# A change to a kernel

A Trainium2 kernel in Tile. Each change is traced through the code before it is run; then its result is given, and at the end why.

## The inputs

From the reference program:

~~~python
D_MODEL = 1024
BATCH = 1
SEQ = 1024
DEPTH = 2
DEC_BATCH = 8
DEC_SEQ = 8
PAST_LEN = 8192
PAGE_SIZE = 128
N_MIXERS = 2
N_A_LAYERS = (DEPTH + 1) // 2
N_B_LAYERS = DEPTH // 2
D_RNN = D_MODEL
RG_BLOCKS = 16
RG_BW = D_RNN // RG_BLOCKS
CONV_W = 4
RG_C = 8.0
GLA_HEADS = 4
GLA_DK = D_MODEL // 2
GLA_DV = D_MODEL
GLA_HK = GLA_DK // GLA_HEADS
GLA_HV = GLA_DV // GLA_HEADS
GLA_RANK = 16
GLA_TAU = 16.0
GLA_CHUNK = 64
GLA_IN = 2 * GLA_DK + 2 * GLA_DV + GLA_RANK
N_MEM = 256
XA_HEADS = 4
XA_HD = D_MODEL // XA_HEADS
D_FF = 4 * D_MODEL
EPS = 1e-6
kernel_name = "hybrid_rglru_gla_memxattn_step"
~~~

The reference program's inputs, by name, type and shape:

~~~text
x_prompt: float32 [1, 1024, 1024]
x_sample: float32 [8, 8, 1024]
mem_prompt: float32 [1, 256, 1024]
state_rglru_h: float32 [1, 8, 1024]
state_rglru_conv: float32 [1, 8, 3, 1024]
state_gla_S: float32 [1, 8, 4, 128, 256]
cache_mem_k: float32 [2, 8, 256, 4, 256]
cache_mem_v: float32 [2, 8, 256, 4, 256]
norm_mix_g: float32 [2, 1024]
norm_xa_g: float32 [2, 1024]
norm_mem_g: float32 [2, 1024]
norm_mlp_g: float32 [2, 1024]
final_norm_g: float32 [1024]
rg_w_in: float32 [1, 1024, 2048]
rg_conv_w: float32 [1, 4, 1024]
rg_conv_b: float32 [1, 1024]
rg_w_a: float32 [1, 16, 64, 64]
rg_b_a: float32 [1, 1024]
rg_w_x: float32 [1, 16, 64, 64]
rg_b_x: float32 [1, 1024]
rg_lambda: float32 [1, 1024]
rg_w_out: float32 [1, 1024, 1024]
gla_w_in: float32 [1, 1024, 3088]
gla_w_a2: float32 [1, 16, 512]
gla_b_a: float32 [1, 512]
gla_norm_g: float32 [1, 256]
gla_w_out: float32 [1, 1024, 1024]
xa_wq: float32 [2, 1024, 1024]
xa_wk: float32 [2, 1024, 1024]
xa_wv: float32 [2, 1024, 1024]
xa_wo: float32 [2, 1024, 1024]
mlp_w1: float32 [2, 1024, 4096]
mlp_w2: float32 [2, 4096, 1024]
~~~

## The kernel

This version passes the check below. Parts that the changes do not touch are left out, as marked.

~~~python
import types
from contextlib import ExitStack
import concourse.bass as bass
import concourse.tile as tile
from concourse import mybir
from concourse.masks import make_identity
F32 = mybir.dt.float32
R32 = mybir.dt.float32r
U8 = mybir.dt.uint8
AF = mybir.ActivationFunctionType
OP = mybir.AluOpType
AX = mybir.AxisListType
# ... lines 13 to 23 stand in the diff
V_N = 51
UNITS = {"kv": 32, "rg": 24, "xa": 16, "ml": 64, "gl": 32}
def f32(ap):
    return ap.bitcast(F32)
def strided(ap, dims):
    return bass.AP(tensor=ap.tensor, offset=ap.offset, ap=[list(ap.ap[0])] + [list(d) for d in dims])
class Step:
    def __init__(self, tc, a, ctx):
# ... lines 32 to 36 left out
        self.hp = pool("hidden")
# ... lines 38 to 51 left out
    def pa(self):
        return self.ps("pa", 2)
    def pb(self):
        return self.ps("pb", 3)
    def pm(self):
        return self.ps("pm", 3)
    def small(self, tag, cols, bufs=4):
        return self.sp.tile([128, cols], F32, name=tag, tag=tag, bufs=bufs)
    def new_phase(self, name, more_raw=0):
        self.more_raw = more_raw
        self.phase_end += UNITS[name[:2]]
        if self.phase_stack is not None:
            self.phase_stack.close()
        self.phase_stack = ExitStack()
        self.ph = self.phase_stack.enter_context(self.tc.tile_pool(name=name, bufs=1))
    def t(self, tag, shape, dtype=F32, bufs=1):
        return self.ph.tile(shape, dtype, name=tag, tag=tag, bufs=bufs)
    def mm3(self, out, lh, ll, rh, rl, first, last):
        mm = self.nc.tensor.matmul
        mm(out, lh, rh, start=first, stop=False)
        mm(out, lh, rl, start=False, stop=False)
        mm(out, ll, rh, start=False, stop=last)
# ... lines 74 to 156 left out
    def get(self):
        out = []
        self.pump()
        for _ in range(2):
            n = self.n_get
            assert n in self.ready, (n, self.n_split, self.n_load)
            hi, lo = self.ready.pop(n)
            out.append((n, hi, lo))
            self.n_get += 1
        return out
# ... lines 167 to 170 left out
    def tick(self):
        due, rest = [], []
        for n, fn in self.defq:
            (due if n <= 1 else rest).append((n - 1, fn))
        self.defq = rest
        for _, fn in due:
            fn()
    def after(self, n, fn):
        self.defq.append((n, fn))
    def pop(self):
        if self.pend:
            self.pend.pop(0)()
            self.tick()
# ... lines 184 to 191 left out
    def gemm_in(self, us, c, banks=None):
# ... lines 193 to 204 left out
    def gemm_tok(self, us, c, t0, tw, out):
        for half, (_, hi, lo) in enumerate(us):
            hv, lv = (t.rearrange("p (k m) -> p k m", k=4) for t in (hi, lo))
            for kk in range(4):
                k = half * 4 + kk
                xs = slice(t0, t0 + tw)
                mm = self.nc.tensor.matmul
# ... lines 212 to 214 left out
    def gemm_out(self, us, hT, c, norm=None, last=False):
        nc, w = self.nc, WID[c]
        hh, hl = hT
        per = 512 // w
# ... lines 219 to 230 left out
        if last:
            self.free(us)
        if norm is not None:
            self.norm_end(c, norm)
    def queue_out(self, us, hT, c, norm):
        self.pend.append(lambda: self.gemm_out(us, hT, c, norm, c == NC - 1))
    def hidden(self):
        hh = self.hp.tile([128, 2, MAXW], R32, name="hh", tag="hh", bufs=2)
        hl = self.hp.tile([128, 2, MAXW], R32, name="hl", tag="hl", bufs=2)
        return hh, hl
    def norm_tile(self, c, m, norm):
        nc, w = self.nc, WID[c]
        x = self.x[c][:, m, :]
        if m == 0:
            self.acc[c] = self.sp.tile([128, MAXW], F32, name="acc", tag="acc", bufs=2)
            nc.scalar.activation(self.acc[c][:, :w], x, AF.Square)
        else:
            sq = self.sp.tile([128, MAXW], F32, name="sq", tag="sq", bufs=2)
# ... lines 249 to 253 left out
        else:
            nc.scalar.activation(self.xh[c][:, m, :], x, AF.Copy, scale=g)
            nc.vector.scalar_tensor_tensor(self.xl[c][:, m, :], x, g, f32(self.xh[c][:, m, :]),
                                           op0=OP.mult, op1=OP.subtract)
# ... lines 258 to 260 left out
    def inv_rms(self, out, ms, rows, cols):
        nc = self.nc
        t = self.small("irms", 4)
        r, cs = out[:rows], slice(0, cols)
        nc.scalar.activation(t[:rows, cs], ms, AF.Ln, bias=self.eps[:rows, :])
        nc.scalar.activation(r, t[:rows, cs], AF.Exp, scale=-0.5)
        u = self.small("irms2", 4)
        nc.vector.scalar_tensor_tensor(u[:rows, cs], ms, EPS, r, op0=OP.add, op1=OP.mult)
        nc.vector.tensor_mul(u[:rows, cs], u[:rows, cs], r)
        nc.vector.tensor_scalar(u[:rows, cs], u[:rows, cs], -0.5, 1.5, op0=OP.mult, op1=OP.add)
        nc.vector.tensor_mul(r, r, u[:rows, cs])
    def rstd_sum(self, c, norm):
        nc = self.nc
# ... lines 274 to 283 stand in the diff
        p = self.pm()
        for j, t0, tw in TILES[c]:
            nc.tensor.transpose(p[:, t0:t0 + tw], self.rtok[:tw, j:j + 1].to_broadcast([tw, 128]), self.ident[:tw, :tw])
        nc.scalar.copy(self.rstd[c], p[:, :w])
# ... lines 288 to 290 left out
    def finish(self, c):
        nc, w = self.nc, WID[c]
        for m in range(NK):
            x = self.x[c][:, m, :]
            (nc.vector if m % 4 else nc.gpsimd).tensor_mul(x, x, self.rstd[c])
            if m % 4 == 3:
                nc.sync.dma_start(self.a.yT[:, m - 3:m + 1, COL[c]:COL[c] + w], self.x[c][:, m - 3:m + 1, :])
# ... lines 298 to 302 left out
    def consts(self):
        nc, a, cp = self.nc, self.a, self.cp
        self.ident = cp.tile([128, 128], F32, name="ident")
        make_identity(nc, self.ident)
# ... lines 307 to 310 left out
        self.rtok = cp.tile([128, 9], F32, name="rtok")
# ... lines 312 to 314 left out
        self.x = [self.xp.tile([128, NK, WID[c]], F32, name=f"x{c}") for c in range(NC)]
        self.xh = [self.xp.tile([128, NK, WID[c]], R32, name=f"xh{c}") for c in range(NC)]
        self.xl = [self.xp.tile([128, NK, WID[c]], R32, name=f"xl{c}") for c in range(NC)]
        self.rstd = [self.xp.tile([128, WID[c]], F32, name=f"rstd{c}") for c in range(NC)]
        self.acc = [None] * NC
    def mem_kv(self):
        nc, a = self.nc, self.a
        self.new_phase("kv", 2)
# ... lines 323 to 326 left out
        hi = [self.t("mh", [128, NK, 256], R32), self.xh[NC - 1]]
        lo = [self.t("ml", [128, NK, 256], R32), self.xl[NC - 1]]
        def parts(l, k):
# ... lines 330 to 352 left out
        tiles = [(c, m) for c in range(NC) for m in range(NK)]
# ... lines 354 to 364 left out
        for l in range(2):
            for is_v in range(2):
                for h in range(4):
                    us = self.get()
# ... lines 369 to 372 left out
                    for half, (_, wh, wl) in enumerate(us):
                        hv, lv = (t.rearrange("p (k m) -> p k m", k=4) for t in (wh, wl))
                        for m in range(2):
                            sl = slice(m * 128, m * 128 + 128)
                            for kk in range(4):
# ... lines 378 to 380 left out
                                if is_v:
                                    mm = nc.tensor.matmul
# ... lines 383 to 398 left out
                    if l == 0:
                        parts(1, n - 1)
                    fill(2)
                    self.tick()
        fill(NK, NC)
    def load_x(self, c):
        nc, a = self.nc, self.a
        for m in range(0, NK, 4):
            nc.sync.dma_start(self.x[c][:, m:m + 4, :], a.xT[:, m:m + 4, COL[c]:COL[c] + WID[c]])
    def rg_consts(self):
# ... lines 409 to 412 left out
        self.hl_prev = t("hlprev")
        nc.scalar.activation(e, lam, AF.Abs)
        nc.scalar.activation(e, e, AF.Exp, scale=-1.0)
        nc.vector.tensor_scalar(s, e, 2.0, None, op0=OP.add)
        nc.vector.reciprocal(s, s)
        nc.vector.tensor_mul(s, s, e)
        nc.vector.tensor_mul(s2, s, s)
        nc.vector.tensor_scalar(p, s2, 1.0 / 17.0, None, op0=OP.mult)
        for n in (15.0, 13.0, 11.0, 9.0, 7.0, 5.0, 3.0):
            nc.vector.scalar_tensor_tensor(p, p, 1.0 / n, s2, op0=OP.add, op1=OP.mult)
        nc.vector.scalar_tensor_tensor(p, p, 1.0, s, op0=OP.add, op1=OP.mult)
        nc.vector.tensor_scalar(s, lam, -1.0, 0.0, op0=OP.mult, op1=OP.max)
        nc.vector.scalar_tensor_tensor(p, p, 2.0, s, op0=OP.mult, op1=OP.add)
        nc.vector.tensor_scalar(self.m8, p, -8.0, None, op0=OP.mult)
        nc.vector.tensor_scalar(self.p8, p, 8.0, None, op0=OP.mult)
        nc.vector.tensor_scalar(self.m16, p, -16.0, None, op0=OP.mult)
    def rg_gate_w(self, g):
        nc, a = self.nc, self.a
        hi = self.t("gwh", [128, 2, 2, 128], R32)
        lo = self.t("gwl", [128, 2, 2, 128], R32)
        for f in range(2):
            raw = self.sp.tile([128, MAXW], F32, name="gw", tag="sq", bufs=2)
            w = raw[:, :256].rearrange("p (q j) -> p q j", q=2)
            nc.gpsimd.memset(raw[:, :256], 0.0)
            for q, src in enumerate((a.rg_w_a[0], a.rg_w_x[0])):
                for s in range(2):
                    nc.sync.dma_start(w[s * 64:s * 64 + 64, q, s * 64:s * 64 + 64], src[4 * g + 2 * f + s])
            nc.scalar.copy(hi[:, f], w)
            nc.vector.tensor_sub(lo[:, f], w, f32(hi[:, f]))
# ... lines 442 to 448 stand in the diff
        def Y(us, us_o, g, c):
            p = self.gemm_in(us, c)
# ... lines 451 to 457 stand in the diff
            if (g, c) == (3, NC - 1):
                self.table(gelu)
            nc.vector.tensor_mul(z, z, xc.pop(c)[:, :, :w])
            hT = self.hidden()
            nc.scalar.copy(hT[0][:, :, :w], z)
            nc.vector.tensor_sub(hT[1][:, :, :w], z, f32(hT[0][:, :, :w]))
            self.queue_out(us_o, hT, c, next_norm if g == 3 else None)
        def X(us, g, c):
            self.need(c, V_MIX)
            p = self.gemm_in(us, c)
# ... lines 468 to 488 stand in the diff
                    parts.append((lambda j, sv=sv: sv[:, :, j:j + 8], xc[c][:, f, 256:320].rearrange("p (b t) -> p b t", b=8)))
                    nc.gpsimd.tensor_copy(self.stage[:, ff, 0:24].rearrange("p (b j) -> p b j", b=8), sv[:, :, 8:11])
                    nc.gpsimd.tensor_copy(self.stage[:, ff, 24:27], s[:, 256:259])
                todo.append((ff, parts))
            for ff, parts in todo:
                for src, dst in parts:
                    nc.vector.tensor_scalar(dst, src(0), self.vec[:, ff, V_CW:V_CW + 1], self.vec[:, ff, V_CB:V_CB + 1],
                                            op0=OP.mult, op1=OP.add)
                    for j in range(1, 4):
                        nc.vector.scalar_tensor_tensor(dst, src(j), self.vec[:, ff, V_CW + j:V_CW + j + 1], dst,
                                                       op0=OP.mult, op1=OP.add)
            ch = self.t("xch", [128, 2, MAXW], R32, 1)
            cl = self.t("xcl", [128, 2, MAXW], R32, 1)
            nc.scalar.copy(ch[:, :, :w], xc[c][:, :, :w])
            nc.vector.tensor_sub(cl[:, :, :w], xc[c][:, :, :w], f32(ch[:, :, :w]))
            xcs[c] = (ch, cl)
        def G(gw, g, c):
            w = WID[c]
            gh, gl = gw
            ch, cl = xcs.pop(c)
            h = xc[c][:, :, :w]
            r, i, e = (self.t(n, [128, 2, MAXW])[:, :, :w] for n in ("rt", "it", "et"))
            for f in range(2):
                for d, q, v in ((r, 0, V_BA), (i, 1, V_BX)):
                    p = self.pm()
                    self.mm3(p[:, :w], gh[:, f, q, :], gl[:, f, q, :], ch[:, f, :w], cl[:, f, :w], True, True)
                    nc.scalar.activation(d[:, f], p[:, :w], AF.Sigmoid, bias=self.vec[:, 2 * g + f, v:v + 1])
            nc.vector.tensor_mul(i, i, h)
            for f in range(2):
                sc = slice(2 * g + f, 2 * g + f + 1)
# ... lines 519 to 525 stand in the diff
            nc.vector.tensor_mul(i, i, r)
            if c == NC - 1:
                tmp = self.small("h0t", 16, 2).rearrange("p (f b) -> p f b", f=2)
                first = lambda t: t[:, :, 256:320].rearrange("p f (b t) -> p f b t", b=8)[:, :, :, 0]
                nc.vector.tensor_mul(tmp, first(e), self.vec[:, 2 * g:2 * g + 2, V_H0:V_H0 + 8])
                nc.vector.tensor_add(first(i), first(i), tmp)
                nc.vector.memset(first(e), 0.0)
            for f in range(2):
                ff = 2 * g + f
# ... lines 535 to 541 stand in the diff
                nc.gpsimd.tensor_copy(st[:, :, 27:35], h[:, :, 256:320].rearrange("p f (b t) -> p f b t", b=8)[:, :, :, 7])
        for g in range(4):
            us_x = self.get()
            us_o = []
            X(us_x, g, 0)
            gw = self.rg_gate_w(g)
            self.tick()
# ... lines 549 to 574 stand in the diff
        nc = self.nc
        norm = V_MLP + l
        self.new_phase(f"mlp{l}", 1)
        self.wide_out = True
        for g in range(16):
# ... lines 580 to 583 left out
            for c in range(NC):
                w = WID[c]
                self.need(c, norm)
                if ua is None:
                    ua = self.get()
# ... lines 589 to 592 left out
                hh, hl = self.hidden()
                r = self.t("r", [128, 2, MAXW], F32, 2)[:, :, :w]
                for f in range(2):
                    nc.vector.scalar_tensor_tensor(r[:, f], p[f][:, :w], 0.0, self.rstd[c], op0=OP.max, op1=OP.mult)
                nc.scalar.activation(r, r, AF.Square)
                nc.scalar.copy(hh[:, :, :w], r)
                nc.vector.tensor_sub(hl[:, :, :w], r, f32(hh[:, :, :w]))
                self.tick()
                self.pop()
                if c == 0:
                    ub = self.get()
                self.queue_out(ub, (hh, hl), c, next_norm if g == 15 else None)
# ... lines 605 to 611 stand in the diff
        def split(ch, cl, src):
# ... lines 613 to 619 stand in the diff
            raw = load(src)
            hi = self.t(tag + "h", [128, 2, 256], R32)
            lo = self.t(tag + "l", [128, 2, 256], R32)
            split(hi, lo, raw)
            return hi, lo
        def Q(h, c):
            if c == 0:
                st["uq"] = self.get()
            p = self.gemm_in(st["uq"], c)
# ... lines 629 to 683 stand in the diff
            for dt in range(2):
# ... lines 685 to 692 stand in the diff
        def vals4(h, o):
            return [load(a.cache_v[l, o * 4 + i, h]) for i in range(4)]
        def dot4(out, o, lhs, rhs):
# ... lines 696 to 699 left out
        def turn(src):
            p = self.pm()
            for s in range(2):
                for o in range(2):
                    nc.tensor.transpose(p[:, s * 256 + o * 128:s * 256 + o * 128 + 128], src[:, o, s * 128:s * 128 + 128],
                                        self.ident)
            return p.rearrange("p (s o c) -> p s o c", s=2, o=2)
        def sample_s(h, o, k4):
            if o == 0:
# ... lines 709 to 715 stand in the diff
            p = turn(P)
            pt = self.t("pt", [128, 2, 2, 128])
            nc.scalar.copy(pt, p)
# ... lines 719 to 726 stand in the diff
                split(view(hT[0]), view(hT[1]), p[:, s].rearrange("p o (i c) -> p o i c", i=4)[:, :, :, 0:8])
        items = [(h, c) for h in range(4) for c in range(NC)]
        st["k"] = load_split(a.mem_kT[l, 0], "k")
        self.need(0, norm)
        Q(0, 0)
        self.tick()
        self.pop()
        scores(0, 0)
        for n, (h, c) in enumerate(items):
# ... lines 736 to 742 left out
            if nxt:
                self.need(nxt[1], norm)
                Q(*nxt)
                self.tick()
            p_trans(h, c)
            if tail:
# ... lines 749 to 751 left out
                P = sample_p(h)
            else:
                self.pop()
            hT = p_v(h, c)
# ... lines 756 to 759 left out
            if tail:
                sample_v(h, P, hT)
                self.pop()
            if uo is None:
                uo = self.get()
            self.queue_out(uo, hT, c, next_norm if h == 3 else None)
    def gla(self, next_norm):
        nc, a = self.nc, self.a
        norm = V_MIX + 1
        self.new_phase("gla")
# ... lines 770 to 777 stand in the diff
        nc.gpsimd.affine_select(tri, ones, pattern=[[1, 128]], compare_op=OP.is_ge, fill=0.0, base=0, channel_multiplier=-1)
        nc.gpsimd.memset(tri[0:64, 64:128], 0.0)
        pmask = self.t("pmask", [128, 128], U8)
        nc.gpsimd.tensor_copy(pmask, tri)
# ... lines 782 to 795 stand in the diff
        awr = self.t("tt", [128, MAXW], F32, 2)[:, :128].rearrange("p (k m) -> p k m", k=NK)
        nc.sync.dma_start(awr, w_in[:, 3072:3088].rearrange("(k p) m -> p k m", p=128))
        awp = self.t("gs", [128, 256], R32, 3).rearrange("p (k m) -> p k m", k=NK)
        nc.scalar.copy(awp[:, :, 0:16], awr)
        nc.vector.tensor_sub(awp[:, :, 16:32], awr, f32(awp[:, :, 0:16]))
        vo = [self.t(f"vo{j}", [128, 256]) for j in range(9)]
        aT, Z, S, s0s = {}, {}, {}, {}
        ss = self.t("oss", [128, 9])
        ro = self.t("oro", [128, 9])
        ntok = self.t("ntok", [128, 9])
        def a_lo(c):
            w = WID[c]
            p = self.pm()
# ... lines 809 to 813 left out
            aT[c] = self.sp.tile([128, MAXW], F32, name="aT", tag=tag, bufs=2)[:32, :w]
            nc.vector.tensor_mul(aT[c], p[:32, :w], self.rstd[c][:32, :])
        def z_chain(h, c):
            w = WID[c]
            if c == 0:
                Z["w"] = wa2 = self.t("wa2", [32, 128], F32, 1)
                for i in range(2):
                    nc.sync.dma_start(wa2[i * 16:i * 16 + 16, :], a.gla_w_a2[0, :, h * 128:h * 128 + 128])
            wa2 = Z["w"]
            p = self.pm()
# ... lines 824 to 841 stand in the diff
                nc.scalar.activation(eg[:, g0:g0 + n], bv[:, :, L - 1], AF.Exp, scale=1.0 / 16.0)
            nc.scalar.activation(e[0][:, :w], bc, AF.Exp, scale=1.0 / 16.0)
            nc.scalar.activation(e[1][:, :w], bc, AF.Exp, scale=-1.0 / 16.0)
            nc.scalar.activation(e[2][:, :w], d[:, :w], AF.Exp, scale=1.0 / 16.0)
            Z[c] = (*e, eg)
        def V(us, h, c):
            for j, t0, tw in TILES[c]:
                p = self.pa()
                self.gemm_tok(us, c, t0, tw, p[:tw, :256])
                self.need_rstd(c, norm)
                nc.scalar.activation(vo[j][:tw, :], p[:tw, :256], AF.Copy, scale=self.rtok[:tw, j:j + 1])
            if c == NC - 1:
                self.free(us)
        def QK(us, h, c):
            w = WID[c]
            p = self.gemm_in(us, c, self.pb)
            if c == NC - 1:
                self.free(us)
            qi, ki, ke, _ = Z[c]
            t = self.t("tt", [128, MAXW], F32, 2)[:, :w]
            nc.vector.scalar_tensor_tensor(t, p[0][:, :w], 128.0 ** -0.5, self.rstd[c], op0=OP.mult, op1=OP.mult)
            nc.vector.tensor_mul(qi[:, :w], qi[:, :w], t)
            t = self.t("tt", [128, MAXW], F32, 2)[:, :w]
            nc.vector.tensor_mul(t, p[1][:, :w], self.rstd[c])
            nc.vector.tensor_mul(ki[:, :w], ki[:, :w], t)
            nc.vector.tensor_mul(ke[:, :w], ke[:, :w], t)
        def core_a(h, c):
            qi, ki, ke, _ = Z[c]
            pk, p = self.pm(), self.pm()
            kT = self.t("kT", [128, 3, 128], F32, 1)
            for i, (j, t0, tw) in enumerate(TILES[c]):
                nc.tensor.transpose(pk[:tw, i * 128:i * 128 + 128], ke[:, t0:t0 + tw], self.ident)
            for i, (j, t0, tw) in enumerate(TILES[c]):
# ... lines 875 to 881 stand in the diff
            return kT
        def o_done(j, tw, p):
# ... lines 884 to 900 stand in the diff
                    n = 2 * i + s
# ... lines 902 to 915 stand in the diff
                    s0 = s0s.pop(b)
                    km = self.t("km", [64, 2, 128], F32, 2)
                    nc.vector.tensor_mul(km, kT[:64, 2:3, :].to_broadcast([64, 2, 128]),
                                         blk[:, b:b + 2, None].to_broadcast([64, 2, 128]))
                    p = self.pm()
                    for i in range(2):
                        g = (b + i) // 4 * 32
                        nc.tensor.matmul(po[g:g + 32, :256], qm[:, b + i, :], s0[:, i, :], start=False, stop=(b + i) % 4 == 3)
                        nc.tensor.matmul(p[:, i * 256:i * 256 + 256], km[:, i, :], vo[8][:64, :], start=True, stop=True)
                    for i in range(2):
                        nc.vector.scalar_tensor_tensor(s0[:, i, :], s0[:, i, :], eg[:, 4 + b + i:5 + b + i],
                                                       p[:, i * 256:i * 256 + 256], op0=OP.mult, op1=OP.add)
                    nc.gpsimd.dma_start(a.S_sample[0, b:b + 2, h].rearrange("b k v -> k b v"), s0)
                o_done(8, 64, po)
        def G(us, h, c):
            out = []
            for j, t0, tw in TILES[c]:
                p = self.pa()
                self.gemm_tok(us, c, t0, tw, p[:tw, :256])
                gs = self.t("gs", [128, 256], F32, 3)
                nc.scalar.activation(gs[:tw], p[:tw, :256], AF.Exp, scale=ntok[:tw, j:j + 1])
                nc.scalar.activation(gs[:tw], gs[:tw], AF.Ln, bias=1.0)
                nc.scalar.activation(gs[:tw], gs[:tw], AF.Exp, scale=-1.0)
                nc.vector.scalar_tensor_tensor(gs[:tw], p[:tw, :256], self.rtok[:tw, j:j + 1], gs[:tw], op0=OP.mult, op1=OP.mult)
                out.append(gs)
            if c == NC - 1:
                self.free(us)
# ... lines 943 to 950 stand in the diff
            for gs, (j, t0, tw) in zip(gss, TILES[c]):
                nc.vector.scalar_tensor_tensor(vo[j][:tw], vo[j][:tw], ro[:tw, j:j + 1], gs[:tw], op0=OP.mult, op1=OP.mult)
        def T(us_o, h, c):
            w = WID[c]
            hT = self.hidden()
            for dt in range(2):
                p = self.pm()
                for j, t0, tw in TILES[c]:
                    nc.tensor.transpose(p[:, t0:t0 + tw], vo[j][:tw, dt * 128:dt * 128 + 128], self.ident[:tw, :tw])
                gn = self.vec[:, dt, V_GN:V_GN + 1]
                nc.scalar.activation(hT[0][:, dt, :w], p[:, :w], AF.Copy, scale=gn)
                nc.vector.scalar_tensor_tensor(hT[1][:, dt, :w], p[:, :w], gn, f32(hT[0][:, dt, :w]),
                                               op0=OP.mult, op1=OP.subtract)
            self.queue_out(us_o, hT, c, next_norm if h == 3 else None)
        for h in range(4):
            us = self.get()
            for c in range(NC):
                self.need(c, norm)
                V(us, h, c)
                self.tick()
                self.pop()
            if h == 0:
                for c in range(NC):
                    a_lo(c)
                nc.vector.tensor_scalar(ntok[:, 0:8], self.rtok[:, 0:8], -1.0, None, op0=OP.mult)
                nc.vector.tensor_scalar(ntok[:64, 8:9], self.rtok[:64, 8:9], -1.0, None, op0=OP.mult)
            S["cur"] = self.t("S", [128, 256], F32, 2)
            nc.gpsimd.memset(S["cur"], 0.0)
            z_chain(h, 0)
# ... lines 980 to 994 stand in the diff
                    uo.extend(self.get())
                    self.pop()
                gss = G(ug, h, c)
# ... lines 998 to 1007 stand in the diff
                    T(uo, h, c - 1)
            self.pop()
            T(uo, h, NC - 1)
    def run(self):
# ... lines 1012 to 1015 left out
        self.rg(V_XA)
# ... lines 1017 to 1021 left out
        while self.pend:
            self.pop()
        while self.defq:
            self.tick()
# ... lines 1026 to 1064 left out
    for name, shape in _OUTS:
# ... lines 1066 to 1076 left out
~~~

## The check

Each version is built for the chip and then run in the instruction-level simulator with its race detector on. The run must end, and the outputs must be finite and agree with the reference within bounds. A version can fail by a data race, a semaphore race, a deadlock, NaN or inf, wrong values, a read of memory that it has not written, or a refusal by the build. The simulator fills memory that was never written with NaN and refuses most reads of bytes that still belong to an earlier tile. Tile gives a tile its slot at its first write; tiles of one tag take their slots in the order in which the code first writes them, while other ready work may be reordered; a deadlock over slots is found when the kernel is built. The race detector takes semaphore waits and drains, with what follows from them, as order. Queue order serves between TensorE's matmuls and transposes, except in the row-tile case below; on another engine it does not order a compute instruction's write after an earlier compute instruction's read, whatever the distance. It also counts as data races, when nothing orders them, two engines on one PSUM bank and 32-partition quadrant, reads included; two matmuls from different row tiles of one tiling mode into one bank and quadrant; and two Pool instructions in which different Q7 cores both read or both write the same 16 partitions, the cores being counted from each operand's start partition. A wait on an engine's compute instruction covers its earlier compute instructions. Most reads of SBUF or PSUM bytes last written under another tensor's name are refused, padding included.

## Change 1, to the kernel above

~~~diff
--- before.py
+++ after.py
@@ -13,11 +13,13 @@
 D = 1024
 NK = D // 128
 EPS = 1e-6
-COL = [0, 256, 512, 768]
-WID = [256, 256, 256, 320]
+COL = [0, 384, 768]
+WID = [384, 384, 320]
+PRO = [384, 384, 256]
 NC = len(COL)
-TILES = [[(0, 0, 128), (1, 128, 128)], [(2, 0, 128), (3, 128, 128)], [(4, 0, 128), (5, 128, 128)],
+TILES = [[(0, 0, 128), (1, 128, 128), (2, 256, 128)], [(3, 0, 128), (4, 128, 128), (5, 256, 128)],
          [(6, 0, 128), (7, 128, 128), (8, 256, 64)]]
+PTILES = [[t for t in ts if t[2] == 128] for ts in TILES]
 MAXW = max(WID)
 V_MIX, V_XA, V_MEM, V_MLP, V_FIN = 0, 2, 4, 6, 8
 V_CW, V_CB, V_BA, V_BX, V_LAM, V_H0, V_CS, V_GB, V_GN = 9, 13, 14, 15, 16, 17, 25, 49, 50
@@ -274,10 +276,10 @@
         p = self.pm()
         for i, (j, t0, tw) in enumerate(TILES[c]):
             nc.tensor.matmul(p[:tw, i:i + 1], self.acc[c][:, t0:t0 + tw], self.ones, start=True, stop=True)
-        j0 = TILES[c][0][0]
-        self.inv_rms(self.rtok[:, j0:j0 + 2], p[:, 0:2], 128, 2)
+        j0, n = TILES[c][0][0], len(PTILES[c])
+        self.inv_rms(self.rtok[:, j0:j0 + n], p[:, 0:n], 128, n)
         if c == NC - 1:
-            self.inv_rms(self.rtok[:, 8:9], p[:64, 2:3], 64, 1)
+            self.inv_rms(self.rtok[:, 8:9], p[:64, n:n + 1], 64, 1)
         self.after(1, lambda: self.rstd_row(c, norm))
     def rstd_row(self, c, norm):
         nc, w = self.nc, WID[c]
@@ -442,7 +444,7 @@
         return hi, lo
     def rg(self, next_norm):
         nc, a = self.nc, self.a
-        self.new_phase("rg", 1)
+        self.new_phase("rg")
         halo = self.t("halo", [128, 2, 3])
         self.stage = self.t("stage", [128, NK, 36])
         xc, xcs = {}, {}
@@ -451,7 +453,7 @@
             if c == NC - 1:
                 self.free(us)
             w = WID[c]
-            z = self.t("gy", [128, 2, MAXW], F32, 2)[:, :, :w]
+            z = self.t("gy", [128, 2, MAXW])[:, :, :w]
             for f in range(2):
                 nc.vector.tensor_mul(z[:, f], p[f][:, :w], self.rstd[c])
             gelu = nc.scalar.activation(z, z, AF.Gelu_apprx_tanh)
@@ -468,21 +470,21 @@
             self.need_rstd(c, V_MIX)
             if c == NC - 1:
                 self.free(us)
-            w = WID[c]
-            xc[c] = self.t("xc", [128, 2, MAXW], F32, 3)
+            w, pw = WID[c], PRO[c]
+            xc[c] = self.t("xc", [128, 2, MAXW], F32, 2)
             todo = []
             for f in range(2):
                 ff = 2 * g + f
-                s = self.t("xs", [128, 3 + 256 + 88], F32, 2)
+                s = self.t("xs", [128, 3 + MAXW], F32, 2)
                 if c == 0:
                     nc.vector.memset(s[:, 0:3], 0.0)
                 else:
                     nc.gpsimd.tensor_copy(s[:, 0:3], halo[:, f, :])
-                nc.vector.tensor_mul(s[:, 3:259], p[f][:, :256], self.rstd[c][:, :256])
-                nc.gpsimd.tensor_copy(halo[:, f, :], s[:, 256:259])
-                parts = [(lambda j, s=s: s[:, j:j + 256], xc[c][:, f, :256])]
+                nc.vector.tensor_mul(s[:, 3:3 + pw], p[f][:, :pw], self.rstd[c][:, :pw])
+                nc.gpsimd.tensor_copy(halo[:, f, :], s[:, pw:pw + 3])
+                parts = [(lambda j, s=s: s[:, j:j + pw], xc[c][:, f, :pw])]
                 if c == NC - 1:
-                    sv = s[:, 259:].rearrange("p (b t) -> p b t", b=8)
+                    sv = s[:, 259:347].rearrange("p (b t) -> p b t", b=8)
                     nc.gpsimd.tensor_copy(sv[:, :, 0:3], self.vec[:, ff, V_CS:V_CS + 24].rearrange("p (b j) -> p b j", b=8))
                     nc.vector.tensor_mul(sv[:, :, 3:11], p[f][:, 256:320].rearrange("p (b t) -> p b t", b=8),
                                          self.rstd[c][:, 256:320].rearrange("p (b t) -> p b t", b=8))
@@ -519,7 +521,7 @@
                 nc.scalar.activation(e[:, f], r[:, f], AF.Exp, scale=self.m8[:, sc])
                 nc.scalar.activation(r[:, f], r[:, f], AF.Tanh, scale=self.p8[:, sc])
             for f in range(2):
-                q = self.t("q", [128, MAXW])[:, :w]
+                q = self.t("xs", [128, 3 + MAXW], F32, 2)[:, :w]
                 nc.scalar.activation(q, e[:, f], AF.Square)
                 nc.vector.scalar_tensor_tensor(r[:, f], q, 1.0, r[:, f], op0=OP.add, op1=OP.mult)
             nc.scalar.activation(r, r, AF.Sqrt)
@@ -535,7 +537,7 @@
                 nc.vector.tensor_tensor_scan(h[:, f], e[:, f], i[:, f], 0.0 if c == 0 else self.hl_prev[:, ff:ff + 1],
                                              OP.mult, OP.add)
             if c < NC - 1:
-                nc.gpsimd.tensor_copy(self.hl_prev[:, 2 * g:2 * g + 2], h[:, :, 255])
+                nc.gpsimd.tensor_copy(self.hl_prev[:, 2 * g:2 * g + 2], h[:, :, PRO[c] - 1])
             else:
                 st = self.stage[:, 2 * g:2 * g + 2, :]
                 nc.gpsimd.tensor_copy(st[:, :, 35], h[:, :, 255])
@@ -549,26 +551,20 @@
             self.pop()
             X(us_x, g, 1)
             self.tick()
+            self.pop()
             G(gw, g, 0)
             self.pop()
+            us_y = self.get()
+            Y(us_y, us_o, g, 0)
+            self.tick()
             X(us_x, g, 2)
             self.tick()
             G(gw, g, 1)
-            us_y = self.get()
-            Y(us_y, us_o, g, 0)
-            self.tick()
-            X(us_x, g, 3)
-            self.tick()
-            G(gw, g, 2)
             Y(us_y, us_o, g, 1)
             self.tick()
             us_o.extend(self.get())
-            G(gw, g, 3)
-            self.pop()
+            G(gw, g, 2)
             Y(us_y, us_o, g, 2)
-            self.tick()
-            self.pop()
-            Y(us_y, us_o, g, 3)
             self.tick()
         nc.gpsimd.dma_start(a.rg_state, self.stage)
     def mlp(self, l, next_norm):
@@ -605,7 +601,7 @@
     def xattn(self, l, next_norm):
         nc, a = self.nc, self.a
         norm = V_XA + l
-        self.new_phase(f"xa{l}", 1)
+        self.new_phase(f"xa{l}")
         qs = self.t("qs", [128, 2, 8, 32])
         nc.gpsimd.memset(qs, 0.0)
         st = {}
@@ -613,7 +609,7 @@
             nc.scalar.copy(ch, src)
             nc.vector.tensor_sub(cl, src, f32(ch))
         def load(src):
-            t = self.t("kvt", [128, 2, 256], F32, 7)
+            t = self.t("kvt", [128, 2, 256], F32, 6)
             nc.sync.dma_start(t, src.rearrange("(t p) c -> p t c", p=128))
             return t
         def load_split(src, tag):
@@ -629,55 +625,59 @@
             if c == NC - 1:
                 self.free(st["uq"])
             self.need_rstd(c, norm)
-            q = self.t("q", [128, 2, 256])
+            pw = PRO[c]
+            q = self.t("q", [128, 2, MAXW])[:, :, :pw]
             for f in range(2):
-                nc.vector.scalar_tensor_tensor(q[:, f, :], p[f][:, :256], 1.0 / 16.0, self.rstd[c][:, :256],
+                nc.vector.scalar_tensor_tensor(q[:, f, :], p[f][:, :pw], 1.0 / 16.0, self.rstd[c][:, :pw],
                                                op0=OP.mult, op1=OP.mult)
                 if c == NC - 1:
                     v8 = lambda ap: ap.rearrange("p (b t) -> p b t", b=8)
                     nc.vector.scalar_tensor_tensor(qs[:, f, :, 0:8], v8(p[f][:, 256:320]), 1.0 / 16.0,
                                                    v8(self.rstd[c][:, 256:320]), op0=OP.mult, op1=OP.mult)
-            qh = self.t("qh", [128, 2, 256], R32)
-            ql = self.t("ql", [128, 2, 256], R32)
+            qh = self.t("qh", [128, 2, MAXW], R32)[:, :, :pw]
+            ql = self.t("ql", [128, 2, MAXW], R32)[:, :, :pw]
             split(qh, ql, q)
             st["q"] = (qh, ql)
         def softmax(p, out):
             mx = self.small("mx", 2)
             sm = self.small("smx", 2)
-            pv = p.rearrange("p (t m) -> p t m", t=2)
-            nc.vector.tensor_reduce(mx, pv, AX.X, OP.max, negate=True)
-            for t in range(2):
+            n = out.shape[1]
+            pv = p[:, :n * 256].rearrange("p (t m) -> p t m", t=n)
+            nc.vector.tensor_reduce(mx[:, :n], pv, AX.X, OP.max, negate=True)
+            for t in range(n):
                 nc.scalar.activation(out[:, t, :], pv[:, t, :], AF.Exp, bias=mx[:, t:t + 1], accum_out=sm[:, t:t + 1])
-            nc.vector.reciprocal(sm, sm)
-            for t in range(2):
+            nc.vector.reciprocal(sm[:, :n], sm[:, :n])
+            for t in range(n):
                 nc.vector.tensor_scalar(out[:, t, :], out[:, t, :], sm[:, t:t + 1], None, op0=OP.mult)
         def scores(h, c):
             qh, ql = st["q"]
             kh, kl = st["k"]
-            p = self.pm()
-            for t in range(2):
-                o = p[:, t * 256:t * 256 + 256]
-                ts = slice(t * 128, t * 128 + 128)
-                for dt in range(2):
-                    mm = nc.tensor.matmul
-                    mm(o, qh[:, dt, ts], kh[:, dt, :], start=dt == 0, stop=False)
-                    mm(o, qh[:, dt, ts], kl[:, dt, :], start=False, stop=False)
-                    mm(o, ql[:, dt, ts], kh[:, dt, :], start=False, stop=dt == 1)
-            P = self.t("P", [128, 2, 256])
-            softmax(p, P)
+            n = PRO[c] // 128
+            P = self.t("P", [128, 3, 256])
+            for b in range(0, n, 2):
+                p = self.pm()
+                for t in range(b, min(b + 2, n)):
+                    o = p[:, (t - b) * 256:(t - b) * 256 + 256]
+                    ts = slice(t * 128, t * 128 + 128)
+                    for dt in range(2):
+                        mm = nc.tensor.matmul
+                        mm(o, qh[:, dt, ts], kh[:, dt, :], start=dt == 0, stop=False)
+                        mm(o, qh[:, dt, ts], kl[:, dt, :], start=False, stop=False)
+                        mm(o, ql[:, dt, ts], kh[:, dt, :], start=False, stop=dt == 1)
+                softmax(p, P[:, b:min(b + 2, n), :])
             st["P", c] = P
         def p_trans(h, c):
             P = st.pop(("P", c))
-            p = self.pm()
+            pw = PRO[c]
+            hh, hl = self.hidden()
             for mt in range(2):
-                for t in range(2):
-                    nc.tensor.transpose(p[:, mt * 256 + t * 128:mt * 256 + t * 128 + 128],
-                                        P[:, t, mt * 128:mt * 128 + 128], self.ident)
-            hh, hl = self.hidden()
-            pv = p.rearrange("p (a b) -> p a b", a=2)
-            split(hh[:, :, :256], hl[:, :, :256], pv)
+                p = self.pm()
+                for t in range(pw // 128):
+                    nc.tensor.transpose(p[:, t * 128:t * 128 + 128], P[:, t, mt * 128:mt * 128 + 128], self.ident)
+                split(hh[:, mt, :pw], hl[:, mt, :pw], p[:, :pw])
             st["PT"] = (hh, hl)
         def p_v(h, c):
+            pw = PRO[c]
             ph_, pl = st.pop("PT")
             vh, vl = st["v"]
             hT = self.hidden()
@@ -685,8 +685,8 @@
                 p = self.pm()
                 ds = slice(dt * 128, dt * 128 + 128)
                 for mt in range(2):
-                    self.mm3(p[:, :256], vh[:, mt, ds], vl[:, mt, ds], ph_[:, mt, :256], pl[:, mt, :256], mt == 0, mt == 1)
-                split(hT[0][:, dt, :256], hT[1][:, dt, :256], p[:, :256])
+                    self.mm3(p[:, :pw], vh[:, mt, ds], vl[:, mt, ds], ph_[:, mt, :pw], pl[:, mt, :pw], mt == 0, mt == 1)
+                split(hT[0][:, dt, :pw], hT[1][:, dt, :pw], p[:, :pw])
             return hT
         def keys4(h, o):
             return [load(a.cache_kT[l, o * 4 + i, h]) for i in range(4)]
@@ -709,7 +709,7 @@
                 st["s"] = self.pb()
             dot4(st["s"], o, lambda s, i: qs[:, s, o * 4 + i, :], k4)
         def sample_p(h):
-            P = self.t("P", [128, 2, 256])
+            P = self.t("P", [128, 3, 256])[:, 0:2, :]
             softmax(st.pop("s"), P)
             return P
         def sample_v(h, P, hT):
@@ -719,8 +719,8 @@
             so = self.pb()
             for o in range(2):
                 dot4(so, o, lambda s, i: pt[:, s, o, i * 32:i * 32 + 32], vals4(h, o))
-            ot = self.t("q", [128, 2, 256])
-            nc.vector.tensor_copy(ot.rearrange("p a b -> p (a b)"), so)
+            ot = self.t("q", [128, 2, MAXW])[:, :, 0:256]
+            nc.vector.tensor_copy(ot, so.rearrange("p (a b) -> p a b", a=2))
             p = turn(ot)
             for s in range(2):
                 view = lambda t: t[:, s, 256:320].rearrange("p (o i t) -> p o i t", o=2, i=4)
@@ -770,8 +770,10 @@
         w_in = a.gla_w_in[0]
         smask = self.t("smask", [128, MAXW])
         nc.gpsimd.memset(smask, 1.0)
-        nc.gpsimd.memset(smask[:, 0:256].rearrange("p (n t) -> p n t", t=64)[:, :, 0], 0.0)
-        nc.gpsimd.memset(smask[:, 256:320].rearrange("p (n t) -> p n t", t=8)[:, :, 0], 0.0)
+        nc.gpsimd.memset(smask.rearrange("p (n t) -> p n t", t=64)[:, :, 0], 0.0)
+        smask8 = self.t("smask8", [128, 64])
+        nc.gpsimd.memset(smask8, 1.0)
+        nc.gpsimd.memset(smask8.rearrange("p (n t) -> p n t", t=8)[:, :, 0], 0.0)
         ones = self.t("tt", [128, MAXW], F32, 2)[:, :128]
         nc.gpsimd.memset(ones, 1.0)
         tri = self.t("tt", [128, MAXW], F32, 2)[:, :128]
@@ -782,14 +784,14 @@
         blk = self.t("blk", [64, 8])
         nc.gpsimd.affine_select(blk, ones[:64, :8], pattern=[[-8, 8]], compare_op=OP.is_ge, fill=0.0, base=0, channel_multiplier=1)
         nc.gpsimd.affine_select(blk, blk, pattern=[[8, 8]], compare_op=OP.is_ge, fill=0.0, base=7, channel_multiplier=-1)
-        tri8 = self.t("tm", [128, MAXW])[:64, :64]
+        tri8 = self.t("ki", [128, MAXW])[:64, :64]
         nc.gpsimd.tensor_mul(tri8.rearrange("p (b t) -> p b t", b=8), tri[:64, :64].rearrange("p (b t) -> p b t", b=8),
                              blk[:, :, None].to_broadcast([64, 8, 8]))
         smk = self.t("smk", [64, 64], U8)
         nc.gpsimd.tensor_copy(smk, tri8)
-        atts = [self.t(f"att{i}", [128, 128]) for i in range(2)]
-        atts.append(self.t("att8", [64, 64]))
-        for t in atts:
+        atts = [self.t(f"att{i}", [128, 128]) for i in range(3)]
+        att8 = self.t("att8", [64, 64])
+        for t in atts + [att8]:
             nc.gpsimd.memset(t, 0.0)
         qm = self.t("qm", [128, 8, 32])
         nc.gpsimd.memset(qm, 0.0)
@@ -824,18 +826,21 @@
             nc.tensor.matmul(p[:, :w], wa2, aT[c], start=True, stop=True)
             gb = self.vec[:, h, V_GB:V_GB + 1]
             t = self.t("tt", [128, MAXW], F32, 2)[:, :w]
-            m = self.t("tm", [128, MAXW], F32, 1)[:, :w]
+            e = [self.t("qi", [128, MAXW], F32, 2), self.t("ki", [128, MAXW]), self.t("ke", [128, MAXW])]
+            m = e[1][:, :w]
             bc = self.t("tt", [128, MAXW], F32, 2)[:, :w]
             nc.scalar.activation(t, p[:, :w], AF.Abs, bias=gb)
             nc.scalar.activation(t, t, AF.Exp, scale=-1.0)
             nc.scalar.activation(t, t, AF.Ln, bias=1.0)
             nc.vector.tensor_scalar(m, p[:, :w], gb, 0.0, op0=OP.add, op1=OP.min)
             nc.vector.tensor_sub(m, m, t)
-            nc.vector.tensor_tensor_scan(bc, smask[:, :w], m, 0.0, OP.mult, OP.add)
-            e = [self.t(n, [128, MAXW], F32, 2) for n in ("qi", "ki", "ke")]
+            pw = PRO[c]
+            nc.vector.tensor_tensor_scan(bc[:, :pw], smask[:, :pw], m[:, :pw], 0.0, OP.mult, OP.add)
+            if c == NC - 1:
+                nc.vector.tensor_tensor_scan(bc[:, pw:], smask8, m[:, pw:], 0.0, OP.mult, OP.add)
             eg = self.t("eg", [128, 12], F32, 2)
             d = self.t("tt", [128, MAXW], F32, 2)
-            for t0, n, L, g0 in ((0, 4, 64, 0),) + (((256, 8, 8, 4),) if c == NC - 1 else ()):
+            for t0, n, L, g0 in ((0, PRO[c] // 64, 64, 0),) + (((256, 8, 8, 4),) if c == NC - 1 else ()):
                 bv = bc[:, t0:t0 + n * L].rearrange("p (n t) -> p n t", t=L)
                 nc.vector.tensor_sub(d[:, t0:t0 + n * L].rearrange("p (n t) -> p n t", t=L),
                                      bv[:, :, L - 1:L].to_broadcast([128, n, L]), bv)
@@ -875,7 +880,7 @@
                 nc.tensor.matmul(p[:tw, i * 128:i * 128 + tw], ki[:, t0:t0 + tw], qi[:, t0:t0 + tw], start=True, stop=True)
             for i, (j, t0, tw) in enumerate(TILES[c]):
                 nc.scalar.copy(kT[:tw, i, :], pk[:tw, i * 128:i * 128 + 128])
-                nc.vector.copy_predicated(atts[i], smk if j == 8 else pmask, p[:tw, i * 128:i * 128 + tw])
+                nc.vector.copy_predicated(att8 if j == 8 else atts[i], smk if j == 8 else pmask, p[:tw, i * 128:i * 128 + tw])
             if c == NC - 1:
                 nc.gpsimd.tensor_copy(strided(qm[:, 0, 0:1], [[128, 2], [40, 4], [1, 8]]),
                                       qi[:, 256:320].rearrange("p (g b t) -> p g b t", g=2, b=4))
@@ -884,17 +889,21 @@
             nc.vector.tensor_copy(vo[j][:tw, :], p[:tw, :256])
             nc.scalar.activation(p[:tw, :256], p[:tw, :256], AF.Square, accum_out=ss[:tw, j:j + 1])
         def load_s0(h, b):
-            s0 = self.t("s0", [128, 2, 256], F32, 3)
+            s0 = self.t("s0", [128, 2, 256], F32, 2)
             nc.sync.dma_start(s0, a.state_gla_S[0, b:b + 2, h].rearrange("b k v -> k b v"))
             s0s[b] = s0
         def core_b(h, c, kT):
             qi, ki, ke, eg = Z.pop(c)
-            kvs = [self.pm(), self.pm()]
-            for i, (j, t0, tw) in enumerate(TILES[c][:2]):
+            kvs = {}
+            for i, (j, t0, tw) in enumerate(PTILES[c]):
+                if i % 2 == 0:
+                    bank = self.pa if i == 0 else self.pb
+                    two = [bank(), bank()]
+                kvs[i] = [t[:, i % 2 * 256:i % 2 * 256 + 256] for t in two]
                 for s in range(2):
-                    nc.tensor.matmul(kvs[s][:, i * 256:i * 256 + 256], kT[s * 64:s * 64 + 64, i, :],
-                                     vo[j][s * 64:s * 64 + 64, :], start=True, stop=True)
-            for i, (j, t0, tw) in enumerate(TILES[c][:2]):
+                    nc.tensor.matmul(kvs[i][s], kT[s * 64:s * 64 + 64, i, :], vo[j][s * 64:s * 64 + 64, :],
+                                     start=True, stop=True)
+            for i, (j, t0, tw) in enumerate(PTILES[c]):
                 p = self.pm()
                 nc.tensor.matmul(p[:, :256], atts[i], vo[j], start=True, stop=False)
                 for s in range(2):
@@ -902,14 +911,14 @@
                     nc.tensor.matmul(p[s * 64:s * 64 + 64, :256], qi[:, t0 + s * 64:t0 + s * 64 + 64], S["cur"],
                                      start=False, stop=True)
                     new = self.t("S", [128, 256], F32, 2)
-                    nc.vector.scalar_tensor_tensor(new, S["cur"], eg[:, n:n + 1], kvs[s][:, i * 256:i * 256 + 256],
+                    nc.vector.scalar_tensor_tensor(new, S["cur"], eg[:, n:n + 1], kvs[i][s],
                                                    op0=OP.mult, op1=OP.add)
                     S["cur"] = new
                 o_done(j, tw, p)
             if c == NC - 1:
                 nc.gpsimd.dma_start(a.S_prompt[0, 0, h], S.pop("cur"))
                 po = self.pa()
-                nc.tensor.matmul(po[:64, :256], atts[2], vo[8][:64, :], start=True, stop=False)
+                nc.tensor.matmul(po[:64, :256], att8, vo[8][:64, :], start=True, stop=False)
                 for b in range(0, 8, 2):
                     if b not in s0s:
                         load_s0(h, b)
@@ -943,8 +952,9 @@
             return out
         def gate(gss, c):
             j0 = TILES[c][0][0]
-            nc.vector.tensor_scalar(ss[:, j0:j0 + 2], ss[:, j0:j0 + 2], 1.0 / 256.0, None, op0=OP.mult)
-            self.inv_rms(ro[:, j0:j0 + 2], ss[:, j0:j0 + 2], 128, 2)
+            n = len(PTILES[c])
+            nc.vector.tensor_scalar(ss[:, j0:j0 + n], ss[:, j0:j0 + n], 1.0 / 256.0, None, op0=OP.mult)
+            self.inv_rms(ro[:, j0:j0 + n], ss[:, j0:j0 + n], 128, n)
             if c == NC - 1:
                 nc.vector.tensor_scalar(ss[:64, 8:9], ss[:64, 8:9], 1.0 / 256.0, None, op0=OP.mult)
                 self.inv_rms(ro[:64, 8:9], ss[:64, 8:9], 64, 1)
@@ -980,15 +990,16 @@
             us = self.get()
             QK(us, h, 0)
             self.tick()
-            z_chain(h, 1)
-            QK(us, h, 1)
-            self.tick()
             ug, uo = None, []
             for c in range(NC):
                 if c == NC - 1:
-                    for b in range(0, 6, 2):
+                    for b in range(0, 4, 2):
                         load_s0(h, b)
                 kT = core_a(h, c)
+                if c + 1 < NC:
+                    z_chain(h, c + 1)
+                    QK(us, h, c + 1)
+                    self.tick()
                 if ug is None:
                     ug = self.get()
                 if c == NC - 1:
@@ -998,10 +1009,6 @@
                 self.tick()
                 core_b(h, c, kT)
                 gate(gss, c)
-                if c + 2 < NC:
-                    z_chain(h, c + 2)
-                    QK(us, h, c + 2)
-                    self.tick()
                 if c == NC - 1:
                     self.pop()
                 if c:
~~~

### Trace

1. The hunks, in order.
- Constants: four chunks become three, `WID = [384, 384, 320]`, `MAXW` 320 to 384; new `PRO`, `PTILES`.
- `rstd_sum`, `gate`: `inv_rms` over n = 3, 3, 2 columns.
- `rg`: no extra raw buffer; `gy` bufs 1; `xc` bufs 2; `xs` 387 wide; `q` joins tag `xs`; `hl_prev` column; new order of X, G, Y, `pop`, `get`.
- `xattn`: `kvt` 7 to 6; `q`, `qh`, `ql` at `MAXW`; `softmax` over n; `P` three deep; one `pm` tile per `mt` in `p_trans`; `p_v` at `pw`; `ot` sliced.
- `gla` setup: `smask`, new `smask8`, `tri8` on tag `ki`, three `atts` and `att8`.
- `z_chain`: `m` aliases `e[1]`; `ki`, `ke` bufs 1; split scan; group count `PRO[c] // 64`.
- `core_b`: `kvs` from `pa`/`pb`; `s0` bufs 2.
- Head loop: `z_chain`/`QK` for c+1 directly after `core_a(h, c)`; two `s0` preloads.

2. Norm. `inv_rms` scratch is 4 columns, n is at most 3. For c=2, n=2, `p[:64, 2:3]` is the column that i=2 (tile 8, tw 64) writes. `rstd_row` transposes into `p[:, :384]`, 1536 B, inside one bank. In `gemm_out`, `per = 512 // w` is 1 for 384 as for 320; the rest of its body is left out. In `mem_kv`, `self.xh[NC - 1]` is still 320 wide.

3. `xc` with two slots in `rg`. Order: X0 (slot A), X1 (B), G0, Y0 (last reader of `xc[0]`), X2 (A), G1, Y1, G2, Y2. The next g's X0 takes B, freed by Y1, and X1 takes A, freed by Y2. Each release precedes the new first write in program order.

4. `xch`/`xcl` have bufs 1, and X1 writes them before G0 reads the pair from X0. Is this a cycle? X1's copy waits for G0's `mm3`, which need `gw`, `ch0` and a `pm` slot. The old loop also put X1 before G0. The new `pop` between them adds a `gemm_out` of the previous g, whose inputs come from Y2 of that g and depend on nothing in X1. `xs`: X1's two tiles are released by their conv reads, which precede the `ch` copy; G0's two `q` tiles come after G0's matmuls and take those slots; X2's `s` follow. No `xs` tile waits on a later reader. `q` is written whole by the Square before it is read.

5. Deferred `gemm_out` and `hidden` (2 slots) in `rg`. For g: the pops are after X0, after X1, after G0, and none later. Y0, Y1, Y2 each take `hidden()` and queue a closure. So three hidden tiles are taken with no pop between: old loop had Y0, Y1, pop, Y2, pop, Y3. New loop, as printed: `Y(0)`, tick, `X(2)`, tick, `G(1)`, `Y(1)`, tick, `us_o.extend`, `G(2)`, `Y(2)`, tick. The removed lines include the `self.pop()` after the old `G(gw, g, 3)` and before `Y(.., 2)`. Y2's `hh` is the third tile on two slots; it needs `gemm_out` of Y0, which is traced at the next g's first pop.

6. Is that late release a deadlock? `gemm_out(Y0)` reads `hT0`, `us_o` and writes `x[0]`; it does not depend on Y2. Reordering of ready work permits it in principle. What is traced between Y2 and that pop: `us_x = self.get()`, X(g+1, 0), `rg_gate_w`. Slots that `gemm_out(Y0)` needs are PSUM tiles, first written in code order per tag. PSUM tiles traced before that pop: Y2's `gemm_in` banks, read by the `z` multiply, and X0's banks, read into `xs`. Y2's `z` (`gy`, bufs 1) needs Y1's `z` released, which needs `hT1`'s slot; that is freed by the previous g's `gemm_out`, popped before Y0. So Y2's banks drain into `z` without `hT2`. X0's banks drain into `xs` tiles, freed by G2's `q`. Neither waits on `hT2`. `xc[2]` is read by `tensor_mul(z, z, xc)`, also before `hT2`. The PSUM chain holds no cycle.

7. Pop count. Three pops at the next g's head drain Y0..Y2 before the next Y0 takes a hidden tile: occupancy then is consistent, Y2's tile waiting only for pop one. After g=3 the three closures pass to `xattn`: `new_phase` closes the `rg` pool, whose `gy` tile is released only when `hT2` is written, which needs `gemm_out(Y0)`. `xattn` begins with `load_split` into the new phase pool, then `self.need(0, norm)`, whose body is left out; the norm of chunk 0 comes from that `gemm_out`, which uses `hp`, `x` and PSUM, none in the phase pool. No cycle shows in the printed lines. Weight slots with `more_raw` 0: `pump` and `free` are left out.

8. `xattn`. `scores`, c=0: b=0 fills `p[:, 0:512]` for t=0,1; b=2 fills a new tile's `[:, 0:256]`, and `softmax` reads `p[:, :256]` with n=1. Each group in a shared bank ends before the next `start`. `p_trans` reads `P[:, t]` for t < pw/128, all written. `kvt` 6: four keys or values at a time plus one `load_split` raw fit; lines 736 to 742, 749 to 751 and 756 to 759 are left out. `ot` writes `[:, :, 0:256]` and `turn` reads only those columns. `so` is one PSUM input.

9. `z_chain`. `tt` (2 slots): `t` written, `bc` written after `m - t`, `d` takes `t`'s slot. `m` is `ki`; both scans read it before `activation(e[1]...)` overwrites it, a dependency on one tile that Tile tracks. Tag `ki` has bufs 1 at both sites; `tri8` is read into `smk` first. `ki`, `ke` of chunk c are read only in `core_a(h, c)`, traced before `z_chain(h, c + 1)`; `core_b` uses `qi` and `eg`, both bufs 2. Scan inputs all start at partition 0. `eg`: c=0 writes columns 0..5, read with n = 2i+s up to 5; c=2 writes 0..3 and 4..11.

10. `core_b` PSUM. `kvs[0]`, `kvs[1]` use two `pa` tiles, s=0 and s=1 (row tiles 0 and 64) in separate tiles, hence separate banks. `kvs[2]` uses two of three `pb`. G's `pa` tiles and QK's `pb` tiles are read earlier in code. VectorE reads `kvs[0][s]` while a matmul writes `kvs[1][s]` in the same bank? Tile serializes two engines on one bank of a tile. `po = self.pa()` waits for the `kvs` readers, which do not need it. Slot reuse across row tiles passes through the VectorE readers' semaphores.

11. `s0`: b=0, 2 preloaded; b=4 waits for the store of b=0 on the GpSimd queue, which needs only earlier work. `atts[2]` is memset, then filled under `pmask` at i=2.

12. Space. `x`, `xh`, `xl` total 1088 columns either way. Hidden grows 2 KiB; phases shed bufs and a raw buffer. The total cannot be formed, since the pool lines are left out.

13. Weighing. No fault follows from the printed lines. The riskiest access is Y2's write of `hh` on a slot freed by a `gemm_out` traced later; step 6 closes it, as that matmul's inputs and banks do not depend on `hT2`. A slot deadlock through unseen weight handling or an SBUF refusal remains possible. The forecast is a pass.

Verdict before the run: it passes the check (chance of passing: 57 in 100).

### Result

The version passed the check. It also gave the right result on a Trainium2 chip.

## Why change 1 passed

A near version failed with a data race:

~~~text
PsumBankConflict: PSUM bank conflict (core 0): PE WRITE(pm_14732) and the earlier PE WRITE(pm_14732) both use PSUM bank 4, partitions 0-31, and nothing orders them: the earlier instruction is PE instruction #9477 and engine PE is only synchronized with PE instructions through #9428. PSUM collision: two Tensor Engine matmuls from different row tiles (stationary operands at SBUF partitions 0 and 64, tiling mode 64x128) write the same PSUM bank quadrant (partitions 0-127 and 0-127) without ordering. The PE array runs different row tiles of one tiling mode concurrently; on trn2 this is NRT error 1004 (PSUM_COLLISION) at 4 or more fp32 columns per matmul and silently wrong sums at 1-2 columns.
[cut]
~~~

From that version to this one:

~~~diff
--- before.py
+++ after.py
@@ -896,14 +896,13 @@
             qi, ki, ke, eg = Z.pop(c)
             kvs = {}
-            def kv(i):
-                j = PTILES[c][i][0]
-                kvs[i] = self.pm()
+            for i, (j, t0, tw) in enumerate(PTILES[c]):
+                if i % 2 == 0:
+                    bank = self.pa if i == 0 else self.pb
+                    two = [bank(), bank()]
+                kvs[i] = [t[:, i % 2 * 256:i % 2 * 256 + 256] for t in two]
                 for s in range(2):
-                    nc.tensor.matmul(kvs[i][:, s * 256:s * 256 + 256], kT[s * 64:s * 64 + 64, i, :],
-                                     vo[j][s * 64:s * 64 + 64, :], start=True, stop=True)
-            kv(0)
+                    nc.tensor.matmul(kvs[i][s], kT[s * 64:s * 64 + 64, i, :], vo[j][s * 64:s * 64 + 64, :],
+                                     start=True, stop=True)
             for i, (j, t0, tw) in enumerate(PTILES[c]):
-                if i + 1 < len(PTILES[c]):
-                    kv(i + 1)
                 p = self.pm()
                 nc.tensor.matmul(p[:, :256], atts[i], vo[j], start=True, stop=False)
@@ -913,5 +912,5 @@
                                      start=False, stop=True)
                     new = self.t("S", [128, 256], F32, 2)
-                    nc.vector.scalar_tensor_tensor(new, S["cur"], eg[:, n:n + 1], kvs[i][:, s * 256:s * 256 + 256],
+                    nc.vector.scalar_tensor_tensor(new, S["cur"], eg[:, n:n + 1], kvs[i][s],
                                                    op0=OP.mult, op1=OP.add)
                     S["cur"] = new
~~~

The most fragile new place is `core_b`, which now handles up to three 128-token tiles per chunk. For each tile, two matmuls take `kT[s * 64:s * 64 + 64, i, :]` as stationary operand, at partitions 0 and 64: two row tiles, both writing all 128 output partitions. The Trainium skill, in "PSUM — Partial Sum Buffer", states that different row tiles must not write one bank at the same time and that software has to order them. The check likewise denies queue order across row tiles of one tiling mode in one bank and quadrant.

The code meets the rule with `two = [bank(), bank()]` and `kvs[i] = [t[:, i % 2 * 256:i % 2 * 256 + 256] for t in two]`: s picks the tile, i picks the columns, so each bank is written by one row tile. i=0 and i=1 share two `pa` tiles, i=2 takes two `pb` tiles. The original kernel was protected the same way by `kvs = [self.pm(), self.pm()]` indexed by s.

The near version took `kvs[i] = self.pm()` and wrote `kvs[i][:, s * 256:s * 256 + 256]`: both row tiles in one bank, back to back. The message names one tile, `pm_14732`, twice, with stationary operands at partitions 0 and 64; among the printed matmuls into a `pm` tile only this pair fits, and the version that passed differs in these lines alone. The near version on a chip: not run.

The trace in hindsight. Step 10 decided it: s=0 and s=1 sit "in separate tiles, hence separate banks". Step 4 is false in "whose inputs come from Y2 of that g": `pend.pop(0)` takes the oldest closure, so the pops after X0, X1 and G0 run those of Y0, Y1 and Y2, and the new one between X1 and G0 runs Y1's; it still depends on nothing in X1. Step 9 is false in "are read only in `core_a(h, c)`": `QK(us, h, c)` also reads `ki` and `ke` in its `tensor_mul` calls, but it too is traced before `z_chain(h, c + 1)`. Step 7 passes over the `memset` of `qs`, which comes before `load_split`, and its list "which uses `hp`, `x` and PSUM" is incomplete: `gemm_out(us, hT, c, ...)` also takes the weights `us`, and with `norm` set `norm_tile` writes `acc` and `sq` in `sp` and `xh`, `xl`; none is printed as a phase tile, so the conclusion stands. Steps 2, 6 and 7 rested on left-out bodies (`gemm_out`, `gemm_in`, `need`, `pump`, `free`), step 8's `kvt` count on the left-out loop, and step 12 formed no total. The pass settles the doubts on slot deadlock, weight slots and SBUF space for this build.

To carry over. When a change re-packs PSUM outputs of matmuls whose stationary operands start at partitions 0 and 64, check that the index selecting the row tile also selects the PSUM tile; disjoint columns of one bank do not separate them.
